# A change to a kernel

A Trainium2 kernel in raw Bass. Each change is traced through the code before it is run; then its result is given, and at the end why.

## The inputs

From the reference program:

~~~python
D_MODEL = 2048
BATCH = 1
SEQ = 256
DEPTH = 2
MIX_WIDTH = D_MODEL
EPS = 1e-6
BLOCK = 128
NEG = -1e30
SWA_WIDTH = MIX_WIDTH // 2
SWA_HEAD_DIM = 64
SWA_Q_HEADS = SWA_WIDTH // SWA_HEAD_DIM
SWA_KV_HEADS = 2
SWA_GROUP = SWA_Q_HEADS // SWA_KV_HEADS
WINDOW = 128
MLA_WIDTH = MIX_WIDTH - SWA_WIDTH
MLA_V_DIM = 128
MLA_HEADS = MLA_WIDTH // MLA_V_DIM
MLA_NOPE_DIM = 128
MLA_ROPE_DIM = 64
MLA_QK_DIM = MLA_NOPE_DIM + MLA_ROPE_DIM
Q_LORA_RANK = 384
KV_LORA_RANK = 256
ROPE_THETA = 10000.0
A_Q = SWA_Q_HEADS * SWA_HEAD_DIM
A_KV = SWA_KV_HEADS * SWA_HEAD_DIM
A_GATE = SWA_WIDTH
B_GATE = MLA_WIDTH
IN_WIDTH = A_Q + 2 * A_KV + A_GATE + Q_LORA_RANK + KV_LORA_RANK + MLA_ROPE_DIM + B_GATE
GRID_W = 64
CTX_LEN = 256
GLA_HEADS = 4
GLA_DK = 256
GLA_DV = 256
GLA_KEY_W = GLA_HEADS * GLA_DK
GLA_VAL_W = GLA_HEADS * GLA_DV
GLA_GATE_RANK = 16
GLA_TAU = 16.0
GLA_CHUNK = 64
CONV_W = D_MODEL // 2
CONV_K = 3
POOL_W = D_MODEL
POOL_WINDOWS = (2, 4, 8, 16)
LN_EPS = 1e-5
def setup_inputs(seed=0):
    out = dict(first_inputs(seed))
    for name, value in second_inputs(seed + 1).items():
        if name != "x":
            out[name + "_2"] = value
    return out
def setup_inputs(seed=0):
    import zlib
    import numpy as np
    out = dict(_drawn_inputs(seed))
    spreads = {}
    factors = {'attn_norm_g': 6.713,
     'swa_sinks': 3.79,
     'q_a_norm_g': 8.0,
     'kv_a_norm_g': 8.0,
     'final_norm_g': 2.761,
     'ctx_2': 6.278,
     'c_ctx_2': 8.0,
     'b_ada_2': 6.702,
     'w_gate_f_2': 8.0,
     'b_gate_f_2': 41.666,
     'w_gate_b_2': 8.0,
     'b_gate_b_2': 35.73,
     'gla_norm_w_2': 64.0,
     'pool_scale_2': 46.945}
    for name, (base, spread) in spreads.items():
        noise = np.random.default_rng([zlib.crc32(name.encode()), seed]).standard_normal(out[name].shape)
        drawn = base * np.exp(spread * noise) if base else spread * noise
        out[name] = jnp.asarray(drawn.astype(out[name].dtype))
    for name, factor in factors.items():
        out[name] = (out[name] * factor).astype(out[name].dtype)
    return out
~~~

## The kernel

This version passes the check below. Parts that the changes do not touch are left out, as marked.

~~~python
import concourse.bass as bass
from concourse import mybir
from contextlib import ExitStack
F32 = mybir.dt.float32
F32R = mybir.dt.float32r
ALU = mybir.AluOpType
ACT = mybir.ActivationFunctionType
AX = mybir.AxisListType
P = 128
TOK = 256
TT = TOK // P
D = 2048
KT = D // P
COLS = 512
KPB = 2
BLK = KPB * COLS
# ... lines 17 to 20 left out
DEPTH = 2
# ... lines 22 to 38 left out
GA, MIDQ, GB, MIDKV, OUTA, OUTB = 32, 48, 52, 68, 72, 88
G_GA, G_MIDQ, G_GB, G_MIDKV, G_OUTA, G_OUTB, G_LAYER = 4, 6, 9, 11, 15, 19, 23
G_BLOCK1 = DEPTH * G_LAYER
AH, AD = 16, 64
MH, MD, MR = 8, 128, 64
MLA_SCALE = float(MD + MR) ** -0.5
# ... lines 45 to 48 left out
def layer_turns(l):
    t = [("x", l, m) for m in (range(4, 8) if l else range(8))]
    t += [("k", l, 0), ("qa", l, 0)] + [("m", l, 0, w, j) for w in range(2) for j in range(2)]
    t += [("qa", l, c) for c in range(1, 4)] + [("lat", l, i) for i in range(3)]
# ... lines 53 to 60 left out
TURNS = [t for l in range(DEPTH) for t in layer_turns(l)] + [("x", DEPTH, m) for m in range(4, 8)]
TURN = {name: n + 1 for n, name in enumerate(TURNS)}
HIGHS = [t for t in TURNS if t[0] in ("x", "lat", "ya", "yb")]
HIGH = {name: n + 1 for n, name in enumerate(HIGHS)}
# ... lines 65 to 74 left out
def at(start, size):
    return slice(start, start + size) if isinstance(start, int) else bass.ds(start, size)
class Chain:
    def __init__(self, eng, sem):
        self.eng, self.sem, self.n, self.before = eng, sem, 0, 0
# ... lines 80 to 83 left out
def build(nc, A, out):
    ctx = ExitStack()
    with ctx:
# ... lines 87 to 104 left out
        stage = sb("stage", [P, RING, BLK])
        wh = sb("wh", [P, SPLITS, KPB, COLS], F32R)
        wl = sb("wl", [P, SPLITS, KPB, COLS], F32R)
        tailr = sb("tailr", [P, 2, COLS], F32R)
# ... lines 109 to 115 stand in the diff
        lxl = sb("lxl", [P, 5, TOK], F32R)
        pa = sb("pa", [P, 2304])
        tab = sb("tab", [P, 1152])
        ident = sb("ident", [P, P])
        ones = sb("ones", [P, P])
        ones_r = sb("ones_r", [P, P], F32R)
        L = [ps(f"L{b}", [P, TT, COLS]) for b in range(2)]
        TP = [ps(f"TP{b}", [P, 2, TOK]) for b in range(2)]
        AB = [ps(f"AB{b}", [P, COLS]) for b in range(2)]
        def ar(a, *shape):
            n = 1
            for s in shape:
                n *= s
            v = arena[:, a:a + n]
            if len(shape) == 2:
                v = v.rearrange("p (a b) -> p a b", a=shape[0])
            elif len(shape) == 3:
                v = v.rearrange("p (a b c) -> p a b c", a=shape[0], b=shape[1])
            return v
# ... lines 135 to 147 stand in the diff
        Kf, Vf = (Xf[:, 2048 * k:2048 * k + 2048].rearrange("p (t n) -> p t n", t=TT) for k in range(2))
        masks, shifts = tab[:, 0:896], tab[:, 896:1152]
        Tb = [pa[:, 512 * b:512 * b + 512].rearrange("p (a b) -> p a b", a=2) for b in range(2)]
        pr = [pa[:, 384 * b:384 * b + 384] for b in range(2)]
        pt = [pa[:, 768 + 384 * b:768 + 384 * b + 384] for b in range(2)]
        rt = [ar(8192 + 512 * b, 512).rearrange("p (t h r) -> p t h r", t=TT, h=8) for b in range(4)]
        def head_tile(first, rest, base, m):
            return first[:, m, :] if m < 4 else rest[:, (m - 4) // 2, base + TOK * (m % 2):base + TOK * (m % 2) + TOK]
# ... lines 156 to 159 left out
        def values_of(h):
            return AB[(h + 1) % 2][:, 384:512] if h < AH else AB[h % 2][:, 0:2 * MD]
# ... lines 162 to 173 left out
        tp_ready, xh_ready = sem("tp_ready"), sem("xh_ready")
# ... lines 175 to 188 left out
        def once(name):
            if name not in made:
                made[name] = sem(name)
            return made[name]
# ... lines 193 to 201 left out
        gate_split = [tailr[0:GK, 0, :], tailr[0:GK, 1, :], flat[0][0:GK, 768:1280], flat[0][0:GK, 0:512]]
# ... lines 203 to 212 left out
        def gate_sums(layer, half):
            high = flat[0][:, 0:1024] if half else tailr[:].rearrange("p a b -> p (a b)")
            return high, flat[1][:, 0:1024], macc[:, 1 - layer * half, :]
        ZT, gateT = ar(0, KT, TOK), ar(4096, KT, TOK)
        first_gate = ar(10240, TT, COLS)
# ... lines 218 to 226 left out
        def edge_pair(v, first, stride, b):
            v, a = pair_from(v, first, stride)
            return v[:, :, a:a + 513 - 2 * b:2 * b].rearrange("p w (n o) -> p w n o", o=1)\
                .to_broadcast([P, 2, TOK // b, b])
        block = ctx.enter_context(nc.Block())
        def split_hi(act, R, s):
            act.wait_ge(full[s], 16 * R + 16)
            act.wait_ge(split_free, 8 * R + s + 1)
            nc.scalar.activation(wh[:, s % SPLITS].rearrange("p a b -> p (a b)"), stage[:, s % RING, :],
                                 ACT.Copy).then_inc(hi_ready, 1)
# ... lines 237 to 245 left out
        def split_lo(dve, R, s):
            dve.wait_ge(hi_ready, 8 * R + s + 1)
            nc.vector.tensor_tensor(wl[:, s % SPLITS].rearrange("p a b -> p (a b)"), stage[:, s % RING, :],
                                    wh[:, s % SPLITS].rearrange("p a b -> p (a b)").bitcast(F32),
                                    ALU.subtract).then_inc(lo_ready, 1)
# ... lines 251 to 281 left out
        def products(dst, slot, k, kt, start, x=(xth, xtl), tiles=range(TT), width=COLS):
# ... lines 283 to 290 left out
        def high_products(dst, slot, kt, start, x=(xth, xtl), tiles=range(TT), width=COLS):
# ... lines 292 to 297 left out
        def low_products(dst, slot, kt, x=(xth, xtl), tiles=range(TT), width=COLS):
# ... lines 299 to 380 left out
        class Uses:
# ... lines 382 to 386 left out
            def hi(self):
                self.h += 1
                return self.h
        def bank_free(m):
            return tp_free[(m - 1) % 2]
        def turned(eng, m):
            eng.wait_ge(bank_free(m), (m + 1) // 2)
        def turn_in(pe, m, srcs, width=P):
            bank = TP[(m - 1) % 2]
# ... lines 396 to 400 left out
            last.then_inc(tp_ready, 1)
        def transposes(pe, u, srcs, width=P):
            turn_in(pe, u.take()[1], srcs, width)
        def turn_hi(act, link, m, dst, scale=None, bias=None):
            bank, n = TP[(m - 1) % 2], dst.shape[1]
            act.wait_ge(tp_ready, m)
            src = bank
            if bias is not None:
                T = Tb[(m - 1) % 2]
# ... lines 410 to 418 left out
            nc.scalar.activation(dst, src[:, 0:n, :], ACT.Copy).then_inc(xh_ready, 1)
        def turn_lo(dve, m, h, hi, lo, scaled, scale=None):
            src, n = (Tb if scaled else TP)[(m - 1) % 2], hi.shape[1]
            dve.wait_ge(xh_ready, h)
            if scale is not None:
# ... lines 424 to 426 left out
                ins.then_inc(bank_free(m), 1)
                return
            nc.vector.tensor_tensor(lo, src[:, 0:n, :], hi.bitcast(F32), ALU.subtract).then_inc(bank_free(m), 1)
# ... lines 430 to 450 left out
        def xt_act(act, u, link, groups, scale=None, bias=None):
# ... lines 452 to 467 left out
        def stats_dve(dve, e, ranges, src, dst, eps):
# ... lines 469 to 473 left out
            nc.vector.reciprocal(dst, dst).then_inc(st_rs, 1)
# ... lines 475 to 482 left out
        def weight_of(p):
# ... lines 484 to 491 left out
            half, g, m = (p - OUTA) // 16, (p - OUTA) % 16 // 4, p % 4
            return OUTA + 8 * g + 4 * half + m
        @block.sync
        def _(sp):
            x = A["x"][0].rearrange("(t p) n -> p t n", p=P)
            for l in range(DEPTH):
                for p in range(N_LAYER):
# ... lines 499 to 503 left out
                    if p == 16:
                        sp.wait_ge(st_sum, 2 * l + 1)
                        sp.dma_start(tail, A["w_tail"][l, :, :]).then_inc(tail_full, 16)
# ... lines 507 to 525 left out
        def mod_op(dve, l, i, o, both, half=0):
# ... lines 527 to 545 left out
        def mod_columns_from(src, which, layer, c, scale):
            nc.vector.scalar_tensor_tensor(out=mcols[:, which, at(c, 8)], in0=src, scalar=1.0 if scale else 0.0,
                                           in1=bcols[:, layer].rearrange("p a b -> p (a b)")[:, at(c, 8)],
                                           op0=ALU.add, op1=ALU.add).then_inc(mod_cols, 1)
        def mod_columns(dve, n, w, turns, which, layer, c, scale):
            if MOD_COLS[n] + w:
                dve.wait_ge(mod_cols, MOD_COLS[n] + w)
            for j, m in enumerate(turns):
                dve.wait_ge(tp_ready, m)
                nc.vector.tensor_reduce(msum[:, 4 * j:4 * j + 4], TP[(m - 1) % 2].rearrange("p a (c n) -> p (a c) n", n=P),
                                        AX.X, ALU.add).then_inc(bank_free(m), 1)
            for m in turns:
                turned(dve, m)
            mod_columns_from(msum, which, layer, c, scale)
        def mod_columns_odd(dve):
            dve.wait_ge(mod_summed, 1)
            mod_columns_from(AB[1][:, 384 + 8:392 + 8], 2, 1, 8, False)
        @block.gpsimd
        def _(pool):
# ... lines 565 to 567 left out
            def head_ready(hd):
# ... lines 569 to 576 left out
                c = slice(GD * hd, GD * hd + GD)
# ... lines 578 to 586 left out
            for cp, both in MOD_SEQ:
                for n in range(KT):
# ... lines 589 to 592 left out
                    if unit == MOD_UNITS:
                        for dst, src in others:
                            pool.dma_start(dst, src).then_inc(tables_loaded, 16)
# ... lines 596 to 598 left out
                    pool.dma_start(mstage[:, unit % MOD_UNITS, :].rearrange("p (c n) -> p c n", c=2),
                                   WM[n // KPB, :, 2 * cp:2 * cp + 2, COLS * k:COLS * k + COLS])\
# ... lines 601 to 603 left out
        def _(act):
# ... lines 605 to 611 left out
            hi = Slots(act, split_hi)
# ... lines 613 to 615 left out
            def turn_modulated(m, which):
                if m < SLOTS:
                    xt_act(act, u, link, ALL_KT[m:m + 1], scale=lambda kt: mcols[:, which, KT + kt:KT + kt + 1],
                           bias=lambda kt: mcols[:, which, kt:kt + 1])
            def turn(name, dst, scale=None, bias=None):
                turn_hi(act, link, TURN[name], dst, scale, bias)
# ... lines 622 to 629 left out
            def attention_layer(l):
                N0, G0, H0, e0 = N_LAYER * l, G_LAYER * l, HEADS * l, 2 * l
                def evac(g, bank, done, dst, scale, fn=ACT.Copy, width=COLS):
# ... lines 633 to 636 left out
                    for t in range(TT):
                        ins = nc.scalar.activation(dst(t), L[bank][:, t, 0:width], fn, scale=scale(t))
                    ins.then_inc(psum_free, 1)
                def evac_in(g, done, fn=ACT.Copy, bank=None):
                    width = NARROW if g == 1 else COLS
                    evac(g, (G0 + (g if bank is None else bank)) % 2, done, lambda t: PROJ[:, t, 512 * g:512 * g + width],
# ... lines 643 to 645 left out
                        act.wait_ge(st_rs, e0 + 2)
                    evac(g, (G0 + g) % 2, done, lambda t: PROJ[:, t, 512 + 512 * g:1024 + 512 * g], lambda t: rstd2[:, t:t + 1])
                def evac_kv(j):
                    if j == 0:
# ... lines 650 to 655 stand in the diff
                    act.wait_ge(ng_ready, H0 + h + 1)
                    for t in range(TT):
                        a, w = (0, 128) if t == 0 else (128, 256)
                        ins = nc.scalar.activation(pr[b][:, a:a + w], pr[b][:, a:a + w], ACT.Exp,
                                                   bias=ngm[:, 2 * b + t:2 * b + t + 1],
                                                   scale=1.0 if swa else MLA_SCALE,
# ... lines 662 to 666 left out
                def probs_turned(h):
                    m = TURN["t", l, h]
                    act.wait_ge(tp_ready, m)
                    nc.scalar.activation(pt[h % 2], TP[(m - 1) % 2].rearrange("p a b -> p (a b)")[:, 0:384],
                                         ACT.Copy).then_inc(bank_free(m), 1)
                if l == 0:
                    act.wait_ge(once("gcols_loaded"), 16)
                    for m in range(4):
                        turn_x(l, m)
                        hi()
                    act.wait_ge(c_loaded, 16)
                    nc.scalar.activation(scols[:], ccols[:], ACT.Silu).then_inc(silu_c, 1)
                for n in range(4, 36):
# ... lines 680 to 690 left out
                    hi()
                    if n == 11:
                        act.wait_ge(st_rs, e0 + 1)
                        act.wait_ge(tables_loaded, 16 * 4)
                    if n % 8 == 3 and n > 8:
                        evac_in((n - 11) // 8, n - 3)
# ... lines 697 to 703 stand in the diff
                    turn(("lat", l, i), kts(lxh, a, n), [gcols[:, l, KT + a + j:KT + a + j + 1] for j in range(n)])
                stats_act_root(act, rstd2, e0 + 1)
                probs(0)
                for h in range(AH):
                    if h == AH - 1:
                        turn(("ya", l, 0), kts(xth, 0))
                    if h == 2:
                        act.wait_ge(tail_full, 16 * l + 16)
                        nc.scalar.activation(tailh, tail, ACT.Copy).then_inc(once("tail_hi"), 1)
                    hi()
# ... lines 714 to 717 left out
                    if h == 14:
                        evac_in(7, MIDKV, bank=G_GB + 1)
# ... lines 720 to 724 left out
                    hi()
# ... lines 726 to 733 left out
                    if h == 10:
                        evac_in(6, GB + 8, ACT.Silu, bank=G_GB)
# ... lines 736 to 740 left out
                hi()
                evac_kv(3)
                hi()
                turn(("ya", l, 3), kts(xth, 6))
                hi()
                act.wait_ge(psum_free, G0 + G_GB + 2 + 2)
                nc.scalar.activation(PROJ[:, :, 3584:4096], PROJ[:, :, 3584:4096], ACT.Silu).then_inc(once("last_gate"), 1)
                hi()
                probs(AH)
                for m in range(MH):
                    h = AH + m
                    hi(2 if m < 4 else 1)
# ... lines 753 to 757 left out
                for n in range(18):
                    hi()
# ... lines 760 to 773 left out
            def evac_to(base, pair, tile):
                def evac(i, b):
                    for t in range(TT):
                        ins = nc.scalar.activation(arena[:, at(base + pair * i + tile * t + 512 * b, 512)], L[b][:, t, :], ACT.Copy)
                    ins.then_inc(psum_free, 1)
                return evac
            def low_rank_part(n):
                act.wait_ge(once("r_ready"), n)
                nc.scalar.activation(rank, AB[1][32:64, 0:TOK], ACT.Copy).then_inc(once("r_part"), 1)
            def low_rank_high(n):
                act.wait_ge(once("r_sum"), n)
                for a in (0, 64):
                    ins = nc.scalar.activation(rt_split[a:a + 32, :], rank, ACT.Copy)
                ins.then_inc(once("r_high"), 1)
            def gate_row_high(layer, half):
                act.wait_ge(mod_sum, mod_done(0, (11 if layer else 8) + half))
                if layer and not half:
                    act.wait_ge(once("gt_ready"), 4)
                high, _, acc = gate_sums(layer, half)
                nc.scalar.activation(high, acc, ACT.Copy).then_inc(once("gate_row_hi"), 1)
            nc.scalar.activation(ones_r[:], ones[:], ACT.Copy).then_inc(once("ones_rounded"), 1)
            evac_ctx = evac_to(0, 2048, 1024)
            def keep_x(c):
                cs = slice(COLS * c, COLS * c + COLS)
                act.dma_start(A["x_kept"][:, :, cs], X[:, :, cs]).then_inc(once("x_kept"), 16)
            for n in range(4, 36):
# ... lines 800 to 805 left out
                hi()
                if n == 12:
                    act.wait_ge(once("wr_loaded"), 16)
                    nc.scalar.activation(wr[:, :, 0:32], pa[:, 1024:1536].rearrange("p (a b) -> p a b", a=KT), ACT.Copy)\
# ... lines 810 to 818 left out
                if 24 <= n < 28:
                    c = n - 24
                    act.wait_ge(once("gate_w"), 64)
                    nc.scalar.activation(gate_split[c], gate_full[:, 512 * c:512 * c + 512], ACT.Copy)\
# ... lines 823 to 860 left out
            for m in range(16):
                n = 4 * (m // 8) + m % 4
                if m % 8 < 4:
# ... lines 864 to 868 left out
                    nc.scalar.activation(E, AB[n % 2][:, :], ACT.Exp, scale=1.0 / 16).then_inc(once("e_ready"), 1)
                else:
                    act.wait_ge(once("state_ready"), n + 1)
                    nc.scalar.activation(ar(4096 + 512 * n, 512), AB[n % 2][:, :], ACT.Copy).then_inc(once("state_done"), 1)
# ... lines 873 to 883 left out
            def decay_abs(hd):
                act.wait_ge(mod_cols, MOD_COLS[7])
                z_uses.clear()
                for d in range(2):
                    bank, m = u.take()
                    z_uses.append(m)
                    act.wait_ge(tp_ready, m)
# ... lines 891 to 921 left out
            for hd in range(GH):
# ... lines 923 to 936 left out
                for v, b in enumerate(LEVELS + [128]):
# ... lines 938 to 953 left out
                    if (hd, v) == (2, 6):
                        for m in z_uses:
                            act.wait_ge(tp_ready, m)
# ... lines 957 to 1002 left out
            def row_load(layer, name, offset):
                src = A["b_ada"][layer, 2 * D:3 * D] if name == "b_ada" else A[name][layer, :]
                act.dma_start(ar(offset, D), src.partition_broadcast(P))\
                    .then_inc(once(f"{name}_row"), 16)
            row_load(0, "b_ada", 4096)
            for c, dst in enumerate((ar(14336, 1024), pa[:, 1024:2048])):
                act.dma_start(dst, A["ln_b"][0, 1024 * c:1024 * c + 1024].partition_broadcast(P))\
                    .then_inc(once("ln_b_row0"), 16)
            evac_ga(1)
            def scaled(t):
                act.wait_ge(once("ln_nmr"), t + 1)
                for c in (2, 3):
                    x = X[:, t, COLS * c:COLS * c + COLS]
                    nc.scalar.activation(x, x, ACT.Identity, scale=rstd[:, t:t + 1], bias=nmr[:, t:t + 1])\
                        .then_inc(once("ln_second"), 1)
            def turn_quad(q, t):
                m = u.take()[1]
                bank, T = quad(m)
                act.wait_ge(tp_ready, m)
                for j in range(4):
                    kt = 4 * q + j
                    ins = nc.scalar.activation(T[:, P * j:P * j + P], bank[:, P * j:P * j + P], ACT.Identity,
                                               scale=mcols[:, 2, KT + kt:KT + kt + 1], bias=mcols[:, 2, kt:kt + 1])
                link(ins)
                nc.scalar.activation(quad_of(xth, q, t), T.rearrange("p (a b) -> p a b", a=4), ACT.Copy).then_inc(xh_ready, 1)
            for n in range(4, 33):
                if n == 32:
                    stats_act_root(act, rstd[:, 0:1], 2 * DEPTH + 2)
                hi()
# ... lines 1032 to 1040 left out
            hi()
            act.wait_ge(once("odd_cols"), 2)
            turn_quad(0, 0)
            hi()
            turn_quad(1, 0)
            stats_act_root(act, rstd[:, 1:2], 2 * DEPTH + 3)
            hi()
# ... lines 1048 to 1054 left out
            def evac_odd(r):
                slots_done(act, ODD + 8 * r + 8)
                bank = L[r % 2]
                for b in range(2):
                    if r == 0:
                        ins = nc.scalar.activation(first_gate[:, b, :], bank[:, b, :], ACT.Copy)
                    else:
                        kt = 4 * (ODD_ORDER[r] % 4) + 2 * b
                        ins = nc.scalar.activation((ZT if r < 5 else gateT)[:, kt:kt + 2, :], quarters(bank)[:, 2 * b:2 * b + 2, :],
                                                   ACT.Copy if r < 5 else ACT.Silu)
                ins.then_inc(psum_free, 1)
            def first_gate_turned():
                for i in range(2):
                    bank, m = u.take()
                    act.wait_ge(tp_ready, m)
                    nc.scalar.activation(gateT[:, 2 * i:2 * i + 2, :], bank[:, :, :], ACT.Silu).then_inc(bank_free(m), 1)
            def pooled_high(m):
                slots_done(act, ODD + 57 + m)
                act.wait_ge(once("pooled"), m // 2 + 1)
                nc.scalar.activation(kts(xth, 2 * m), ZT[:, 2 * m:2 * m + 2, :], ACT.Copy).then_inc(once("z_high"), 1)
            for n in range(4, 68):
                hi()
# ... lines 1077 to 1086 left out
            hi(4)
            for i in range(4):
                if i:
                    hi(2)
# ... lines 1091 to 1093 left out
                nc.scalar.activation(kts(xth, 4 * i, 4), ZT[:, 4 * i:4 * i + 4, :], ACT.Copy).then_inc(once("y_high"), 1)
# ... lines 1095 to 1097 left out
            hi(OUTO + 4 * SLOTS - hi.n)
# ... lines 1099 to 1101 left out
        def _(dve):
# ... lines 1103 to 1111 left out
            def turn(name, hi, low, scaled, scale=None):
                turn_lo(dve, TURN[name], HIGH[name], hi, low, scaled, scale)
            def turn_x(l, m):
                scale = [gcols[:, l, 2 * m + j:2 * m + j + 1] for j in range(2)] if l < DEPTH else None
                turn(("x", l, m), kts(xth, 2 * m), kts(xtl, 2 * m), l == DEPTH, scale)
            def turn_lat(l, i):
# ... lines 1118 to 1134 stand in the diff
            def attention_layer(l):
                N0, G0, H0, e0 = N_LAYER * l, G_LAYER * l, HEADS * l, 2 * l
                cos, sin = rope_t[:, 0], rope_t[:, 1]
                mods = iter([(1, o, True) for o in range(2 * KT)])
                def mod(k=1):
                    for _ in range(k):
                        mod_op(dve, l, *next(mods))
                def mod_unit(i, w):
                    mod_columns(dve, 2 * l + i, w, [TURN["m", l, i, w, j] for j in range(2)], 1 - w, 0, 8 * l + KT * i, i == 1)
                def rope_k():
# ... lines 1145 to 1151 stand in the diff
                    nc.vector.tensor_tensor(t1, x1, cos, ALU.mult)
                    nc.vector.tensor_tensor(t2, x2, sin, ALU.mult)
                    nc.vector.tensor_tensor(t3, x2, cos, ALU.mult)
                    link(nc.vector.tensor_tensor(t4, x1, sin, ALU.mult))
                    for j in range(2):
                        nc.vector.tensor_tensor(krr[:, :, j, 0:32], t1, t2, ALU.subtract)
# ... lines 1158 to 1160 left out
                def rope_q(step):
# ... lines 1162 to 1169 left out
                    elif step < 4:
                        nc.vector.tensor_tensor(rt[2][:, t], x2, cb, ALU.mult)
                        link(nc.vector.tensor_tensor(rt[3][:, t], x1, sbb, ALU.mult))
                    else:
                        nc.vector.tensor_tensor(x1, rt[0][:, t], rt[1][:, t], ALU.subtract)
# ... lines 1175 to 1177 left out
                def scores(h):
# ... lines 1179 to 1181 left out
                    link(nc.vector.scalar_tensor_tensor(out=pr[b], in0=D3 if swa else M3,
                                                        scalar=-SLOPES[h] if swa else 1.0,
                                                        in1=AB[b][:, 0:384], op0=ALU.mult, op1=ALU.add))
                    nc.vector.tensor_reduce(mx[:, 2 * b:2 * b + 1], pr[b][:, 0:128], AX.X, ALU.max)
                    link(nc.vector.tensor_reduce(mx[:, 2 * b + 1:2 * b + 2], pr[b][:, 128:384], AX.X, ALU.max))
                    if swa:
                        nc.vector.tensor_scalar(ngm[:, 2 * b:2 * b + 2], mx[:, 2 * b:2 * b + 2],
                                                sinks[:, l, h:h + 1], -1.0, ALU.max, ALU.mult).then_inc(ng_ready, 1)
# ... lines 1190 to 1195 stand in the diff
                    a, w = (2048 + AD * h, AD) if swa else (3072 + MD * (h - AH), MD)
                    if h in (0, 8):
                        dve.wait_ge(psum_free, G0 + G_GA + h // 8 + 1 + 2)
                    if h == AH:
# ... lines 1200 to 1214 left out
                def evac_add(half, g):
                    slots_done(dve, N0 + (OUTB if half else OUTA) + 4 * g + 4)
                    b = (G0 + (G_OUTB if half else G_OUTA) + g) % 2
                    for t in range(TT):
                        xs = X[:, t, COLS * g:COLS * g + COLS]
# ... lines 1220 to 1226 left out
                for n in range(4, 36):
# ... lines 1228 to 1231 left out
                    lo()
                    mod_op(dve, l, 0, n - 4, True)
                    if n == 28:
# ... lines 1235 to 1242 stand in the diff
                nc.vector.tensor_scalar(rstd2[:, 0:2], ss2[:, 0:2], 1.0 / 384, EPS, ALU.mult, ALU.add)
                nc.vector.tensor_scalar(rstd2[:, 2:4], ss2[:, 2:4], 1.0 / 256, EPS, ALU.mult, ALU.add).then_inc(st_ms, 1)
# ... lines 1245 to 1255 stand in the diff
                turn_lat(l, 1)
                turn_lat(l, 2)
                scores(0)
# ... lines 1259 to 1261 left out
                for h in range(AH):
# ... lines 1263 to 1272 left out
                    if h == 2:
                        dve.wait_ge(once("tail_hi"), l + 1)
                        nc.vector.tensor_tensor(taill, tail, tailh.bitcast(F32), ALU.subtract)\
# ... lines 1276 to 1281 left out
                copy_turned(("qr", l, 0), qrT[:, 0:2, :])
                copy_turned(("qr", l, 1), qrT[:, 2:4, :])
                lo()
                turn(("ya", l, 3), kts(xth, 6), kts(xtl, 6), False)
                copy_turned(("qn", l, 0), qkn_pair(qnT, PROJ, 512, 0))
                lo()
                copy_turned(("kn", l, 0), qkn_pair(knT, KV, 0, 0))
# ... lines 1289 to 1291 left out
                copy_turned(("qn", l, 1), qkn_pair(qnT, PROJ, 512, 1))
                copy_turned(("kn", l, 1), qkn_pair(knT, KV, 0, 1))
                lo()
                for m in range(MH):
# ... lines 1296 to 1301 left out
                    if m < 2:
                        copy_turned(("qn", l, 2 + m), qkn_pair(qnT, PROJ, 512, 2 + m))
                        copy_turned(("kn", l, 2 + m), qkn_pair(knT, KV, 0, 2 + m))
# ... lines 1305 to 1327 left out
            def mod_next(k):
                i = len(MOD_BLOCK1) + k // KT
                mod_op(dve, 0, i, k % KT, False, half=i % 2 if i < 8 else (i + 1) % 2)
# ... lines 1331 to 1336 left out
            def low_rank_sum(n):
                dve.wait_ge(once("r_part"), n)
                nc.vector.tensor_tensor(rank, AB[1][0:32, 0:TOK], rank, ALU.add).then_inc(once("r_sum"), 1)
            def gates_to_rows(n):
                dve.wait_ge(once("r_high"), n)
                nc.vector.tensor_tensor(rt_split[32:64, :], rank, rt_split[0:32, :].bitcast(F32), ALU.subtract)\
# ... lines 1343 to 1347 left out
            for n in range(4, 36):
# ... lines 1349 to 1360 left out
                if n == 12:
                    dve.wait_ge(once("wr_hi"), 1)
                    nc.vector.tensor_tensor(wr[:, :, 32:64], pa[:, 1024:1536].rearrange("p (a b) -> p a b", a=KT),
                                            wr[:, :, 0:32].bitcast(F32), ALU.subtract).then_inc(once("wr_ready"), 1)
# ... lines 1365 to 1387 left out
            for k in range(4):
# ... lines 1389 to 1392 left out
                nc.vector.tensor_tensor(LA, LA, LN, ALU.subtract).then_inc(once("la_ready"), 2)
# ... lines 1394 to 1417 left out
            def decay_logs(hd):
                dve.wait_ge(once("ln_ready"), 8 + 2 * hd + 2)
                for d in range(2):
                    bank, m = u.take()
                    dst = decays(hd)[:, 512 - 512 * d:1024 - 512 * d]
                    nc.vector.scalar_tensor_tensor(out=dst, in0=bank.rearrange("p a b -> p (a b)"), scalar=0.0, in1=dst,
                                                   op0=ALU.min, op1=ALU.subtract).then_inc(bank_free(m), 1)
            def gate_row_low(layer, half):
                high, low, acc = gate_sums(layer, half)
                dve.wait_ge(once("gate_row_hi"), 2 * layer + half + 1)
# ... lines 1428 to 1431 left out
                nc.vector.tensor_tensor(low, acc, high.bitcast(F32), ALU.subtract).then_inc(once("gate_row_lo"), 1)
# ... lines 1433 to 1448 left out
            for hd in range(GH):
# ... lines 1450 to 1453 left out
                for dst, sc in ((QT, GD ** -0.5), (KTt, 1.0)):
                    bank, m = u.take()
                    dve.wait_ge(tp_ready, m)
                    nc.vector.tensor_scalar(dst, bank.rearrange("p a b -> p (a b)"), sc, None, ALU.mult).then_inc(bank_free(m), 1)
# ... lines 1458 to 1466 left out
                def masked(v):
                    k = 9 * hd + v
                    bank = AB[(v + 1) % 2][:, 0:256].rearrange("p (j i) -> p j i", j=TT)
                    dve.wait_ge(once("lv_ready"), 8 * hd + v + 1)
                    dve.wait_ge(added, k + 1)
                    if v < len(LEVELS):
                        mk = masks[:, P * v:P * v + P].bitcast(mybir.dt.uint32).rearrange("p (a n) -> p a n", a=1)
                        nc.vector.copy_predicated(ATd, mk.to_broadcast([P, TT, P]), bank).then_inc(added, 1)
                    else:
                        nc.vector.tensor_copy(ATo, bank).then_inc(added, 1)
# ... lines 1477 to 1546 left out
            def tap(c, k):
# ... lines 1548 to 1553 left out
                dst = a_x[:, :, cs] if k == 0 else Vf[:, :, cs] if k == 2 else centre
                w = cw[k][:, cs].rearrange("p (t n) -> p t n", t=1).to_broadcast([P, TT, 512])
                nc.vector.tensor_tensor(dst, a_c[:, :, cs], w, ALU.mult).then_inc(once("tapped"), 1)
            def conv_sum(n):
# ... lines 1558 to 1560 left out
                nc.vector.tensor_tensor(centre[:, t, :], AB[n % 2][:, :], centre[:, t, :], ALU.add).then_inc(once("shift_read"), 1)
# ... lines 1562 to 1594 left out
            def gate_rows(layer, half):
# ... lines 1596 to 1600 left out
                dve.wait_ge(once("gt_done"), 4 * layer + 2 * half + 2)
# ... lines 1602 to 1631 left out
            def odd_columns():
                dve.wait_ge(once("ln_cols"), 32)
                dve.wait_ge(mod_cols, MOD_COLS[8])
                scale, shift = mcols[:, 2, KT:2 * KT], mcols[:, 2, 0:KT]
                link(nc.vector.tensor_tensor(lcols[:, 1, :], lcols[:, 1, :], scale, ALU.mult))
                nc.vector.tensor_tensor(shift, shift, lcols[:, 1, :], ALU.add).then_inc(once("odd_cols"), 1)
                nc.vector.tensor_tensor(scale, scale, lcols[:, 0, :], ALU.mult).then_inc(once("odd_cols"), 1)
# ... lines 1639 to 1651 left out
            def last_norm(t):
# ... lines 1653 to 1656 left out
                for c in range(2):
                    nc.vector.scalar_tensor_tensor(out=x[c], in0=x[c], scalar=moments[:, t, 0:1], in1=ar(12288 + 1024 * c, 1024),
                                                   op0=ALU.subtract, op1=ALU.mult).then_inc(once("x_last"), 1)
# ... lines 1660 to 1671 left out
            def turn_quad(q, t):
                T = quad(u.take()[1])[1]
                dve.wait_ge(xh_ready, u.hi())
                nc.vector.tensor_tensor(quad_of(xtl, q, t), T.rearrange("p (a b) -> p a b", a=4),
                                        quad_of(xth, q, t).bitcast(F32), ALU.subtract).then_inc(bank_free(u.n), 1)
# ... lines 1677 to 1714 left out
            def pool_rows(g, step):
# ... lines 1716 to 1718 left out
                if g == 0:
# ... lines 1720 to 1723 left out
                    else:
                        nc.vector.tensor_tensor(tokens[:, :, 0:64], tokens[:, :, 0:64], tokens[:, :, 0:64], ALU.subtract)
                        nc.vector.scalar_tensor_tensor(out=tokens[:, :, 64:256], in0=near, scalar=0.5, in1=tokens[:, :, 64:256],
                                                       op0=ALU.mult, op1=ALU.subtract).then_inc(once("pooled"), 1)
# ... lines 1728 to 1795 left out
            for g in range(4):
# ... lines 1797 to 1800 left out
                elif g:
# ... lines 1802 to 1815 left out
        def _(pe):
            u = Uses()
            pe.wait_ge(k_ready, 1)
            def warm(n):
                for _ in range(n):
                    nc.tensor.matmul(AB[0][:, 0:P], ones[:], ones[:], start=True, stop=True)
# ... lines 1822 to 1825 left out
            def turn_sums(l, i, w, turns):
                pe.wait_ge(mod_sum, mod_done(l, i + 1))
                for j, m in enumerate(turns):
                    turned(pe, m - 2)
                    for c in range(4):
                        a = 512 * j + P * c
                        last = nc.tensor.transpose(TP[(m - 1) % 2][:, c // 2, P * (c % 2):P * (c % 2) + P], macc[:, w, a:a + P], ident[:])
                    last.then_inc(tp_ready, 1)
            def odd_columns():
                pe.wait_ge(mod_sum, mod_done(0, 10))
                for j in range(8):
                    last = nc.tensor.matmul(AB[1][:, 392 + j:393 + j], macc[:, 0, P * j:P * j + P], ones[:, 0:1], start=True, stop=True)
# ... lines 1838 to 1840 left out
            def turn(name, srcs):
                turn_in(pe, TURN[name], srcs)
            def turn_rows(name, src, kt, n=2):
                turn(name, [lambda t, a=P * (kt + j): src[:, t, a:a + P] for j in range(n)])
            def turn_x(l, m):
                if l == 0:
                    pe.wait_ge(x_loaded[m // 2] if m else once("x_first"), 16)
                elif l == DEPTH:
# ... lines 1849 to 1852 left out
            def attention_layer(l):
                N0, G0, H0 = N_LAYER * l, G_LAYER * l, HEADS * l
                lx = lxh, lxl
                def step(p):
                    n = N0 + p
                    if p < GB and p >= MIDQ:
# ... lines 1859 to 1861 left out
                        elif i == 2:
# ... lines 1863 to 1868 left out
                        else:
# ... lines 1870 to 1874 left out
                            for t in range(TT):
                                xh, xl = (v[:, 2, t * P:t * P + P] for v in lx)
                                for a, b in ((xh, tailh), (xh, taill), (xl, tailh)):
# ... lines 1878 to 1880 left out
                    elif MIDKV <= p < OUTA:
                        slot(pe, n, G0 + G_MIDKV + p - MIDKV, 3, True, lx)
                    elif p >= OUTA:
                        half, g, m = (p - OUTA) // 16, (p - OUTA) % 16 // 4, p % 4
                        if g == 0:
                            turned(pe, TURN["yb" if half else "ya", l, m])
                        slot(pe, n, G0 + (G_OUTB if half else G_OUTA) + g, 8 * half + 2 * m, m == 0)
                    else:
                        q = p if p < MIDQ else p - GB
                        slot(pe, n, G0 + (0 if p < MIDQ else G_GB) + q // SLOTS, KPB * (q % SLOTS), q % SLOTS == 0,
                             width=NARROW if p // SLOTS == 1 else COLS)
                def first_slot():
# ... lines 1893 to 1899 left out
                    turned(pe, TURN["x", 0, 0])
# ... lines 1901 to 1908 left out
                def scores(h):
# ... lines 1910 to 1912 left out
                    if h >= AH:
                        pe.wait_ge(o_done, H0 + max(AH, h - 1))
                        for name in ("qn", "kn"):
                            turned(pe, TURN[name, l, (h - AH) // 2])
# ... lines 1917 to 1923 stand in the diff
                            last = nc.tensor.matmul(AB[b][:, o], qrT[:, m % 4, qs], krT[:, m // 4, keys], start=False, stop=True)
                    last.then_inc(s_ready, 1)
                def turn_probs(h):
                    m = TURN["t", l, h]
                    turned(pe, m - 2)
                    pe.wait_ge(p_ready, H0 + h + 1)
                    flat = TP[(m - 1) % 2].rearrange("p a b -> p (a b)")
                    for j in range(3):
                        last = nc.tensor.transpose(flat[:, j * P:j * P + P], pr[h % 2][:, j * P:j * P + P], ident[:])
                    last.then_inc(tp_ready, 1)
                def values(h):
                    b = h % 2
                    turned(pe, TURN["t", l, h])
                    if h < AH:
                        a, w, V = 384 + AD * (h // 8), AD, PROJ
# ... lines 1939 to 1949 left out
                for m in range(SLOTS):
# ... lines 1951 to 1954 left out
                    else:
                        turned(pe, TURN["x", l, m])
# ... lines 1957 to 1965 left out
                def turn_qa(c):
                    turn_rows(("qa", l, c), PROJ, 8 + 2 * c)
# ... lines 1968 to 1972 left out
                def turn_unit(i, w):
                    turn_sums(l, i, w, [TURN["m", l, i, w, j] for j in range(2)])
# ... lines 1975 to 1985 left out
                turned(pe, TURN["qa", l, 2])
                turned(pe, TURN["qa", l, 3])
# ... lines 1988 to 2020 left out
                turned(pe, TURN["qr", l, 0])
                turned(pe, TURN["qr", l, 1])
# ... lines 2023 to 2051 left out
            def modulation_gate(layer, half):
                high, low, _ = gate_sums(layer, half)
                pe.wait_ge(once("gate_row_lo"), 2 * layer + half + 1)
                for c in range(2):
# ... lines 2056 to 2059 left out
                    nc.tensor.matmul(AB[c][:, :], ones_r[:], low[:, cs], start=False, stop=True).then_inc(once("gt_ready"), 1)
# ... lines 2061 to 2135 left out
            def head_gates(hd):
                for d in range(2):
                    bank, m = u.take()
# ... lines 2139 to 2144 left out
                    last.then_inc(tp_ready, 1)
# ... lines 2146 to 2166 left out
            for hd in range(GH):
# ... lines 2168 to 2177 left out
                for v in range(8):
                    bank = AB[(v + 1) % 2]
# ... lines 2180 to 2183 left out
                    qs, ks = QKv[v % 2]
# ... lines 2185 to 2237 left out
            def turn_quad(q, t):
# ... lines 2239 to 2244 left out
                last.then_inc(tp_ready, 1)
# ... lines 2246 to 2342 left out
def kernel(**inputs):
# ... lines 2344 to 2348 left out
    for l in range(DEPTH):
        w = a["w_in"][l]
        qa, ka, va, ga, cq, ckv, kr, gb = np.split(w, [1024, 1152, 1280, 2304, 2688, 2944, 3008], axis=1)
        pad = np.zeros((D, 64), w.dtype)
        qa = qa.reshape(D, 2, 8, AD).transpose(0, 2, 1, 3).reshape(D, AH * AD)
# ... lines 2354 to 2399 left out
~~~

## The check

Each version is built for the chip and then run in the instruction-level simulator with its race detector on. The run must end, and the outputs must be finite and agree with the reference within bounds. A version can fail by a data race, a semaphore race, a deadlock, NaN or inf, wrong values, a read of memory that it has not written, or a refusal by the build. The simulator fills memory that was never written with NaN and refuses most reads of bytes that still belong to an earlier tile. The race detector takes semaphore waits and drains, with what follows from them, as order. Queue order serves between TensorE's matmuls and transposes, except in the row-tile case below; on another engine it does not order a compute instruction's write after an earlier compute instruction's read, whatever the distance. It also counts as data races, when nothing orders them, two engines on one PSUM bank and 32-partition quadrant, reads included; two matmuls from different row tiles of one tiling mode into one bank and quadrant; and two Pool instructions in which different Q7 cores both read or both write the same 16 partitions, the cores being counted from each operand's start partition. A wait on an engine's compute instruction covers its earlier compute instructions. Most reads of SBUF or PSUM bytes last written under another tensor's name are refused, padding included.

## Change 1, to the kernel above

~~~diff
--- before.py
+++ after.py
@@ -109,7 +109,9 @@
         xth = sb("xth", [P, KT, TOK], F32R)
         xtl = sb("xtl", [P, KT, TOK], F32R)
         X = sb("X", [P, TT, D])
+        heads_at = nc.sbuf_base + 4 * 10240
         arena = sb("arena", [P, 15360])
+        heads = nc.alloc_sbuf_tensor_at("heads", [P, 20, TOK], F32R, offset=heads_at)
         mstage = sb("mstage", [P, MOD_UNITS, 2 * COLS])
         macc = sb("macc", [P, 2, 2 * COLS])
         lxh = sb("lxh", [P, 5, TOK], F32R)
@@ -135,13 +137,15 @@
         PROJ = ar(0, TT, 4096)
         KV = ar(8192, TT, 2048)
         TB = 12288
-        qaT, kaT = ar(TB, 8, TOK), ar(TB + 2048, 2, TOK)
+        queries = [heads[:, 8 * g:8 * g + 8, :] for g in range(2)]
+        keys_hi, keys_lo = heads[:, 16:18, :], heads[:, 18:20, :]
+        HALF = [slice(0, 64), slice(64, 128)]
         qnT, knT = ar(TB, 4, TOK), ar(TB + 1024, 4, TOK)
         qrT = ar(TB + 2048, 4, TOK)
         krT = pa[:, 1792:2304].rearrange("p (a b) -> p a b", a=2)
         krr = pa[:, 1536:1792].rearrange("p (t j r) -> p t j r", t=TT, j=2)
         JUNK = 8192
-        tail, tailh, taill = ar(8192 + 2048, COLS), tailr[:, 0, :], tailr[:, 1, :]
+        tail, tailh, taill = ar(8192 + 1536, COLS), tailr[:, 0, :], tailr[:, 1, :]
         D3, M3 = tab[:, 0:384], tab[:, 384:768]
         rope_t = tab[:, 768:896].rearrange("p (k t r) -> p k t r", k=2, t=TT)
         Xf = X.rearrange("p t n -> p (t n)")
@@ -650,6 +654,13 @@
                         act.wait_ge(qr_ready, l + 1)
                     evac(j, (G0 + G_MIDKV + j) % 2, MIDKV + j + 1, lambda t: KV[:, t, 512 * j:512 * j + 512],
                          lambda t: rstd2[:, 2 + t:3 + t])
+                def queries_high(c):
+                    m = TURN["qa", l, c]
+                    act.wait_ge(tp_ready, m)
+                    for g in range(2):
+                        ins = nc.scalar.activation(queries[g][HALF[g], 2 * c:2 * c + 2, :], TP[(m - 1) % 2][HALF[g], :, :], ACT.Copy,
+                                                   scale=AD ** -0.5)
+                    ins.then_inc(once("queries_high"), 1)
                 def probs(h):
                     b = h % 2
                     swa = h < AH
@@ -697,7 +708,17 @@
                 act.wait_ge(psum_free, G0 + R_QKV + 2)
                 stats_act_sum(act, [(PROJ[:, t, 512:896], ss2[:, t:t + 1], 384) for t in range(TT)]
                               + [(PROJ[:, t, 0:256], ss2[:, 2 + t:3 + t], 256) for t in range(TT)], e0 + 1, JUNK)
-                hi(5)
+                hi(2)
+                m = TURN["k", l, 0]
+                act.wait_ge(tp_ready, m)
+                for g in range(2):
+                    for rows in HALF:
+                        ins = nc.scalar.activation(keys_hi[rows, g, :], TP[(m - 1) % 2][HALF[g], 0, :], ACT.Copy)
+                ins.then_inc(once("keys_high"), 1)
+                queries_high(0)
+                hi(3)
+                for c in range(1, 4):
+                    queries_high(c)
                 for i, (a, n) in enumerate(LAT_KT):
                     if i == 1:
                         hi()
@@ -1118,17 +1139,16 @@
                 a, n = LAT_KT[i]
                 turn(("lat", l, i), kts(lxh, a, n), kts(lxl, a, n), False,
                      [gcols[:, l, KT + a + j:KT + a + j + 1] for j in range(n)])
-            def copy_turned(name, dst, scale=None):
+            def copy_turned(name, dst):
                 m = TURN[name]
                 bank = TP[(m - 1) % 2]
                 dve.wait_ge(tp_ready, m)
                 if name[0] == "k":
-                    for j, keys in enumerate(dst):
-                        for half in range(2):
-                            p = slice(64 * half, 64 * half + 64)
-                            ins = nc.vector.tensor_copy(keys[p, half, :], bank[p, j, :])
-                elif scale:
-                    ins = nc.vector.tensor_scalar(dst, bank[:, :, :], scale, None, ALU.mult)
+                    for half, p in enumerate(HALF):
+                        nc.vector.tensor_copy(krT[p, half, :], bank[p, 1, :])
+                    dve.wait_ge(once("keys_high"), name[1] + 1)
+                    for half, p in enumerate(HALF):
+                        ins = nc.vector.tensor_tensor(keys_lo[p, half, :], bank[p, 0, :], keys_hi[p, half, :].bitcast(F32), ALU.subtract)
                 else:
                     ins = nc.vector.tensor_copy(dst, bank[:, :, :])
                 ins.then_inc(bank_free(m), 1)
@@ -1145,7 +1165,7 @@
                     dve.wait_ge(psum_free, G0 + 2 + 2)
                     x1, x2 = PROJ[:, :, 896:928], PROJ[:, :, 928:960]
                     t1, t2, t3, t4 = (ar(TB + 64 * k, TT, 32) for k in range(4))
-                    for keys in (kaT, krT):
+                    for keys in (keys_lo.bitcast(F32), krT):
                         for half in range(2):
                             ins = nc.vector.memset(keys[64 - 64 * half:128 - 64 * half, half, :], 0.0)
                     ins.then_inc(once("keys_zeroed"), 1)
@@ -1190,6 +1210,14 @@
                     else:
                         nc.vector.tensor_scalar(ngm[:, 2 * b:2 * b + 2], mx[:, 2 * b:2 * b + 2], -MLA_SCALE,
                                                 None, ALU.mult).then_inc(ng_ready, 1)
+                def queries_low(c):
+                    m = TURN["qa", l, c]
+                    dve.wait_ge(once("queries_high"), 4 * l + c + 1)
+                    for g in range(2):
+                        q = queries[g][:, 2 * c:2 * c + 2, :]
+                        ins = nc.vector.scalar_tensor_tensor(out=q[HALF[1 - g]], in0=TP[(m - 1) % 2][HALF[g], :, :], scalar=AD ** -0.5,
+                                                             in1=q[HALF[g]].bitcast(F32), op0=ALU.mult, op1=ALU.subtract)
+                    ins.then_inc(bank_free(m), 1)
                 def outputs(h):
                     b = h % 2
                     swa = h < AH
@@ -1235,8 +1263,8 @@
                         rope_k()
                 lo()
                 dve.wait_ge(once("keys_zeroed"), l + 1)
-                copy_turned(("k", l, 0), (kaT, krT))
-                copy_turned(("qa", l, 0), qaT[:, 0:2, :], AD ** -0.5)
+                copy_turned(("k", l, 0), krT)
+                queries_low(0)
                 lo()
                 mod_unit(0, 0)
                 dve.wait_ge(st_sum, e0 + 2)
@@ -1245,11 +1273,11 @@
                 lo()
                 mod_unit(0, 1)
                 lo()
-                copy_turned(("qa", l, 1), qaT[:, 2:4, :], AD ** -0.5)
-                copy_turned(("qa", l, 2), qaT[:, 4:6, :], AD ** -0.5)
+                queries_low(1)
+                queries_low(2)
                 mod()
                 lo()
-                copy_turned(("qa", l, 3), qaT[:, 6:8, :], AD ** -0.5)
+                queries_low(3)
                 turn_lat(l, 0)
                 mod()
                 lo()
@@ -1917,7 +1945,9 @@
                     for q, keys, o in ((0, slice(0, P), slice(0, P)), (1, slice(0, TOK), slice(P, 384))):
                         qs = slice(q * P, q * P + P)
                         if h < AH:
-                            last = nc.tensor.matmul(AB[b][:, o], qaT[:, h % 8, qs], kaT[:, h // 8, keys], start=True, stop=True)
+                            q = queries[h // 8][:, h % 8, qs]
+                            nc.tensor.matmul(AB[b][:, o], q, keys_hi[:, h // 8, keys], start=True, stop=False)
+                            last = nc.tensor.matmul(AB[b][:, o], q, keys_lo[:, h // 8, keys], start=False, stop=True)
                         else:
                             m = h - AH
                             nc.tensor.matmul(AB[b][:, o], qn(m)[:, qs], kn(m)[:, keys], start=True, stop=False)
~~~

### Trace

**Step 1. The diff, hunk by hunk.**
- H1: new F32R tensor `heads` [P, 20, 256], aliased into `arena` at word 10240.
- H2: `qaT`, `kaT` give way to `queries`, `keys_hi`, `keys_lo`, all views of `heads`; `tail` moves from `ar(10240)` to `ar(9728)`.
- H3: ScalarE `queries_high(c)` reads the TP bank of turn "qa"; new semaphore `queries_high`.
- H4: ScalarE reads the TP bank of turn "k" into `keys_hi`; new semaphore `keys_high`; `hi(5)` becomes `hi(2)` plus `hi(3)`.
- H5: VectorE `copy_turned` for "k": `krT` copies, a wait on `keys_high`, subtracts into `keys_lo`.
- H6: the memset now zeroes halves of `keys_lo.bitcast(F32)`.
- H7 to H9: VectorE `queries_low(c)` replaces the scaled copies.
- H10: SWA scores become two accumulating matmuls.

**Step 2. H1 and H2, addresses.**
`heads` is 20 × 256 = 5120 words, arena words 10240 to 15360, the end of `arena`. `queries[0]` is 10240–12288, `queries[1]` 12288–14336, `keys_hi` 14336–14848, `keys_lo` 14848–15360. `tail` is now 9728–10240, just below `heads`. It overlaps `rt[3]` = `ar(8192 + 1536, 512)`; the waits between the tail split and `rope_q` are left out. Whether `nc.sbuf_base` equals the arena's start without padding is builder behaviour that the code does not show. SBUF use does not grow.

**Step 3. The two names over the same bytes.**
Does anything read arena 10240–15360 after a `heads` write without rewriting it? `KV` (8192–12288) is written by `evac_kv`; `qnT`, `knT`, `qrT` (12288–15360) are written by `copy_turned` after the `h` loop. Both come before their reads in the printed order.

In the other direction, `queries` rows `HALF[g]` are written by ScalarE and rows `HALF[1 - g]` by VectorE for c = 0..3, so all 8 heads and 128 partitions are covered. `keys_hi` is written for both `rows` and both g. `keys_lo` is half memset, half subtract. Every byte read under `heads` has a `heads` writer.

**Step 4. H4 and H5, the turn "k" bank, layer 0.**
Turns x0..x7 take m = 1..8, so `TURN["k",0,0]` = 9 and the bank is `TP[0]`. `TP[0]` is [P, 2, 256] fp32 = 2048 bytes per partition, exactly one bank. TensorE's last transpose does `last.then_inc(tp_ready, 1)`, which brings `tp_ready` to 9.

ScalarE: `act.wait_ge(tp_ready, m)`, then four activations:
- g = 0 reads `TP[0][0:64, 0, :]` twice (quadrants 0, 1);
- g = 1 reads `TP[0][64:128, 0, :]` twice (quadrants 2, 3);
- the last increments `keys_high` to 1.

VectorE: `dve.wait_ge(once("keys_zeroed"), 1)`, `dve.wait_ge(tp_ready, m)`, then `nc.vector.tensor_copy(krT[p, half, :], bank[p, 1, :])` for p = 0:64 and p = 64:128. Only after these two copies stands `dve.wait_ge(once("keys_high"), name[1] + 1)`.

So both engines read `TP[0]` on the same quadrants, ScalarE columns 0–255 and VectorE columns 256–511. Does another wait order the two `krT` copies against the four activations?

**Step 5. Testing for an indirect order.**
The link between the engines here is `hi_ready` and `split_free`. In the loops over `range(4, 36)` each engine calls `hi()` or `lo()` once per trip; with the four calls before the loop, both stand at 36 slots on leaving it, if the left-out lines add none.
- ScalarE then runs `hi(2)`, slots 37 and 38, and then the keys copies. The next `hi_ready` increments, from `hi(3)`, come after them.
- VectorE runs one `lo()`, slot 37, which waits on `hi_ready` for slot 37, and then `copy_turned(("k", l, 0), krT)`. That increment precedes the keys copies on ScalarE, so it does not cover them.
- In the other direction, ScalarE's `hi(2)` waits on `split_free`, which frees a split slot used `SPLITS` slots earlier. VectorE's next increments after the `krT` copies are `bank_free(m)`, on the subtract that itself waits for `keys_high`, and later `lo_ready`. `hi` of slot 38 cannot need `lo` of slot 38, since that `lo` waits on it.
- `st_sum`, incremented by `stats_act_sum` before `hi(2)`, is also too early; VectorE waits on it after `copy_turned`.

No printed wait puts either side after the other. Both are released by `tp_ready` ≥ 9. The Trainium skill, "PSUM — Partial Sum Buffer", states that two engines on one bank and quadrant collide, a ScalarE read with a VectorE read included, even at disjoint columns. The check counts the same pair as a data race. Layer 1 repeats it with `keys_high` ≥ 2.

**Step 6. The `keys_lo` subtract.**
It waits `keys_high` ≥ l + 1, which covers all four activations and `keys_hi`. Its SBUF input and output start on the same partition p. `bank_free(m)` rides on the last subtract, so TensorE's reuse of the bank follows both readers. The memset halves (64:128 for half 0, 0:64 for half 1) are disjoint from the subtract's, and `keys_zeroed` orders them.

**Step 7. `queries_high` and `queries_low`.**
c = 0 has m = 10, bank `TP[1]`. ScalarE increments `queries_high` once per call: 1..4 in layer 0, 5..8 in layer 1. VectorE waits `4 * l + c + 1`: 1, 2, 3, 4 and then 5..8. VectorE reads the bank only after ScalarE's reads, and frees it itself; that wait closes the bank here. Each `scalar_tensor_tensor` has one PSUM input and one SBUF input.

Its output starts on the other half from its inputs, as do two of the `keys_hi` copies. The Trainium skill does not say whether the build accepts that for 64 partitions. The same holds for an fp32 memset into bytes that an F32R matmul reads.

`queries_high(0)` writes arena 12288–12800 on partitions 64:128, over `t1..t4` (12288–12544) of `rope_k`. It follows `tp_ready` ≥ 10, and turn "k" transposes the rope result; that wait on TensorE is in left-out lines.

**Step 8. Deadlock.**
ScalarE order: keys (m = 9), queries 0 (m = 10), `hi(3)`, queries 1..3 (m = 15, 16, 17), lat. Turns 11–14 are freed by `mod_unit` on VectorE, between `lo()` calls for slots 38–40, which `hi(2)` and `hi(3)` supply. m = 17 needs the bank of m = 15, freed by `queries_low(1)`, which needs only `queries_high` ≥ 2. `lo()` of slot 41 stands before `queries_low(3)`, while ScalarE reaches 41 in `hi(3)`, before `queries_high(1)`. No cycle appears in the printed lines.

**Step 9. H10, values.**
For g = 0, q holds the high part on rows 0:64 and the low part on 64:128. `keys_hi` is duplicated on both halves, giving (qh + ql)·kh. `keys_lo` is nonzero on rows 0:64 only, giving qh·kl. g = 1 mirrors this. Each group opens and closes before the next `start=True` on `AB[b]`, so the written-bits hold. The sum is the intended score.

**Step 10. Weighing.**
The unordered ScalarE and VectorE reads of `TP[0]` in steps 4 and 5 occur at turn 9 of layer 0 and lack an order on every schedule. A build refusal of the cross-half operands or the memset is possible but not shown. The `tail` and `rt[3]` overlap would come later. The forecast is a data race, reported as a PSUM bank conflict.

Verdict before the run: it fails with a data race (chance of passing: 9 in 100).

### Result

The version failed with a data race.

~~~text
PsumBankConflict: PSUM bank conflict (core 0): DVE READ(TP0) and the earlier Activation READ(TP0) both use PSUM bank 4, partitions 0-31, and nothing orders them: the earlier instruction is Activation instruction #76 and engine DVE is only synchronized with Activation instructions through #73.
Prior Instruction I-1443 : ACT Activation out=[dt.float32r@heads_49_set+331776:[[5120, 64], [1, 256]]] in=[dt.float32@TP0_set:[[512, 64], [1, 256]], 0, 1, 0] func=ActivationFunctionType.Copy 
Current Instruction I-4202 : DVE TensorCopy wait:S[tp_ready]>=9 out=[dt.float32@pa_set+1792:[[2304, 64], [1, 256]]] in=[dt.float32@TP0_set+256:[[512, 64], [1, 256]]] 
~~~

## Trying a fix

Steps 4 and 5 already found this fault. DVE I-4202 is the first `krT` copy, released by `tp_ready` >= 9; the earlier Activation #76 (I-1443) reads `TP0` into `heads`, while DVE is synchronized only through #73. The wait on `keys_high` must precede both copies. `queries_low` already waits before its bank reads.

~~~diff
--- before.py
+++ after.py
@@ -1145,7 +1145,7 @@
                 dve.wait_ge(tp_ready, m)
                 if name[0] == "k":
+                    dve.wait_ge(once("keys_high"), name[1] + 1)
                     for half, p in enumerate(HALF):
                         nc.vector.tensor_copy(krT[p, half, :], bank[p, 1, :])
-                    dve.wait_ge(once("keys_high"), name[1] + 1)
                     for half, p in enumerate(HALF):
                         ins = nc.vector.tensor_tensor(keys_lo[p, half, :], bank[p, 0, :], keys_hi[p, half, :].bitcast(F32), ALU.subtract)
~~~

`keys_high` rises on the last of the four activations, so the wait covers all ScalarE reads of `TP0` before either copy, in both layers. No signal stood between the old and new places of the wait, so the move adds no deadlock. The remaining risk is a fault hidden behind this one: the moved `tail` over `rt[3]`, or the aliased `heads` against left-out uses of `arena`. The printed order makes both unlikely. Chance of passing: 77 in 100.

The patched version passed the check.

The run confirms that the earlier wait closes the fault, in simulation and not on a chip. It cures it: ScalarE's reads are now ordered before the `krT` copies. It gives up the chance for those copies to start on `tp_ready` alone. The try's "must precede both copies" is too strong: an increment after the copies, with a wait on it in ScalarE before its reads, would order them too. The try's estimate for the moved `tail` and the aliased `heads` also rested on left-out lines, which the printed order alone cannot settle.

## Why change 1 failed

The rule that decides the case is that two engines on one PSUM bank and quadrant need an order, reads and disjoint columns included. It comes from the Trainium skill, "PSUM — Partial Sum Buffer", and the check applies it. Before the change VectorE was the bank's only printed reader in turn "k", and `tp_ready` ordered it after TensorE. On a chip, reads that overlap in time would raise the collision error and return wrong data.

The trace in hindsight. Steps 4 and 5 decided it and hold. The slot numbers 36 to 41 in steps 5 and 8 rested on left-out lines, as did the `tail` and `rt[3]` overlap in step 2 and the `t1..t4` overlap in step 7; `nc.sbuf_base` in step 2 rested on builder behaviour that the code does not show. The conflict arose in simulation, so the build accepted the cross-half operands and the fp32 memset. The patched version keeps the `tail` overlap, the aliasing and those operands, and the check finds no fault in them; this settles nothing about the chip.

To carry over. When a change adds a second engine as reader or writer of a PSUM bank, list every access of both engines to that bank and quadrant, other columns included, and check that each cross-engine pair is ordered, in either direction. A wait placed just before the instruction that consumes the new data does not order the accesses that stand before the wait.
